# A change to a kernel

A Trainium2 kernel in Tile. Each change is traced through the code before it is run; then its result is given, and at the end why.

## The inputs

From the reference program:

~~~python
D_MODEL = 1024
BATCH = 1
SEQ = 1024
DEPTH = 1
DEC_BATCH = 1
DEC_SEQ = 1024
PAST_LEN = 128
D_MIX = D_MODEL
MLA_HEADS = 4
NOPE_DIM = 128
ROPE_DIM = 64
V_DIM = 128
QK_DIM = NOPE_DIM + ROPE_DIM
Q_LORA = 256
KV_LORA = 128
ROPE_THETA = 10000.0
Q_BLOCK = 128
MLA_WIDTH = MLA_HEADS * V_DIM
FOURIER_WIDTH = D_MIX - MLA_WIDTH
F_GROUPS = 8
F_GROUP_DIM = FOURIER_WIDTH // F_GROUPS
D_IN = Q_LORA + KV_LORA + ROPE_DIM + FOURIER_WIDTH
D_FF = int(math.ceil(8 * D_MODEL / 3 / 256) * 256)
N_MOD = 6
EPS = 1e-6
kernel_name = "hybrid_mla_fnet_adaln_encoder"
_drawn_inputs = setup_inputs
def setup_inputs(seed: int = 0) -> dict:
    key = jax.random.key(seed)
    ks = jax.random.split(key, 24)
    f32 = jnp.float32
    def nrm(k, shape, fan_in, mult=1.0):
        return jax.random.normal(k, shape, f32) * (mult * fan_in ** -0.5)
    def gain(k, shape):
        return 1.0 + 0.05 * jax.random.normal(k, shape, f32)
    return {
        "x_prompt": jax.random.normal(ks[0], (BATCH, SEQ, D_MODEL), f32),
        "x_sample": jax.random.normal(ks[1], (DEC_BATCH, DEC_SEQ, D_MODEL), f32),
        "c_prompt": jax.random.normal(ks[2], (BATCH, D_MODEL), f32),
        "c_sample": jax.random.normal(ks[3], (DEC_BATCH, D_MODEL), f32),
        "w_ada": nrm(ks[4], (DEPTH, D_MODEL, N_MOD * D_MODEL), D_MODEL, 0.5),
        "b_ada": 0.02 * jax.random.normal(ks[5], (DEPTH, N_MOD * D_MODEL), f32),
        "g_mix": gain(ks[6], (DEPTH, D_MODEL)),
        "w_in": nrm(ks[7], (DEPTH, D_MODEL, D_IN), D_MODEL),
        "g_q_lat": gain(ks[8], (DEPTH, Q_LORA)),
        "w_uq": nrm(ks[9], (DEPTH, Q_LORA, MLA_HEADS * QK_DIM), Q_LORA),
        "g_kv_lat": gain(ks[10], (DEPTH, KV_LORA)),
        "w_ukv": nrm(ks[11], (DEPTH, KV_LORA, MLA_HEADS * (NOPE_DIM + V_DIM)), KV_LORA),
        "w_four": nrm(ks[12], (DEPTH, F_GROUPS, F_GROUP_DIM, F_GROUP_DIM), F_GROUP_DIM),
        "w_out": nrm(ks[13], (DEPTH, D_MIX, D_MODEL), D_MIX),
        "g_ffn": gain(ks[14], (DEPTH, D_MODEL)),
        "w_gate": nrm(ks[15], (DEPTH, D_MODEL, D_FF), D_MODEL),
        "w_up": nrm(ks[16], (DEPTH, D_MODEL, D_FF), D_MODEL),
        "w_down": nrm(ks[17], (DEPTH, D_FF, D_MODEL), D_FF),
        "g_final": gain(ks[18], (D_MODEL,)),
    }
def setup_inputs(seed=0):
    import zlib
    import numpy as np
    out = dict(_drawn_inputs(seed))
    spreads = {}
    factors = {'b_ada': 2.799,
     'g_mix': 6.41,
     'g_q_lat': 8.0,
     'w_uq': 3.144,
     'g_kv_lat': 8.0,
     'g_ffn': 3.898}
    for name, (base, spread) in spreads.items():
        noise = np.random.default_rng([zlib.crc32(name.encode()), seed]).standard_normal(out[name].shape)
        drawn = base * np.exp(spread * noise) if base else spread * noise
        out[name] = __import__('jax').numpy.asarray(drawn.astype(out[name].dtype))
    for name, factor in factors.items():
        out[name] = (out[name] * factor).astype(out[name].dtype)
    return out
~~~

## The kernel

This version passes the check below. Parts that the changes do not touch are left out, as marked.

~~~python
# ... lines 1 to 4 stand in the diff
import concourse.bass as bass
import concourse.tile as tile
from concourse import mybir
from concourse.masks import make_identity
from concourse._compat import with_exitstack
F32 = mybir.dt.float32
F32R = mybir.dt.float32r
BF16 = mybir.dt.bfloat16
AF = mybir.ActivationFunctionType
# ... lines 14 to 17 left out
P = 128
# ... lines 19 to 26 left out
KVL = 128
# ... lines 28 to 46 left out
def hybrid_encoder_kernel(ctx: ExitStack, tc: tile.TileContext, a: dict):
    nc = tc.nc
    here = {}
    def rd(t):
        return t.bitcast(F32)
    def split(hi, lo, src):
        here["a"] = nc.scalar.copy(hi, src).ins
        here["v"] = nc.vector.tensor_tensor(out=lo, in0=src, in1=rd(hi), op=ALU.subtract).ins
# ... lines 55 to 57 left out
    def chained(f, *args):
        with tc.issue_after(here["pe"]):
            return f(*args)
    def behind():
        st = ExitStack()
        st.enter_context(tc.issue_after(here["a"]))
        st.enter_context(tc.issue_after(here["v"]))
        return st
    def mm3(out, lh, ll, rh, rl, first, last, cont=False):
        nc.tensor.matmul(out, lh, rh, start=first, stop=False, skip_group_check=cont)
        nc.tensor.matmul(out, lh, rl, start=False, stop=False, skip_group_check=cont)
        here["pe"] = nc.tensor.matmul(out, ll, rh, start=False, stop=last, skip_group_check=cont).ins
    const = ctx.enter_context(tc.tile_pool(name="const", bufs=1))
    tiny = ctx.enter_context(tc.tile_pool(name="tiny", bufs=4))
    dram = ctx.enter_context(tc.tile_pool(name="dram", bufs=1, space=DRAM))
# ... lines 73 to 80 left out
    def rstd(ms, n, rest=None):
        v = tiny.tile([P, 4], F32, name="rs_v")[:, :n]
        y = tiny.tile([P, 4], F32, name="rs_y")[:, :n]
        w = tiny.tile([P, 4], F32, name="rs_w")[:, :n]
        r = tiny.tile([P, 4], F32, name="rs_r")[:, :n]
        if rest is None:
            nc.gpsimd.tensor_scalar(out=v, in0=ms, scalar1=EPS, scalar2=None, op0=ALU.add)
        else:
            nc.gpsimd.tensor_tensor(out=v, in0=ms, in1=rest, op=ALU.add)
# ... lines 90 to 92 left out
        nc.gpsimd.tensor_scalar(out=w, in0=w, scalar1=-0.5, scalar2=1.5, op0=ALU.mult, op1=ALU.add)
        here["p"] = here["rs"] = nc.gpsimd.tensor_tensor(out=r, in0=w, in1=y, op=ALU.mult).ins
# ... lines 95 to 116 left out
    def sub(out, x, y, eng):
        return eng.tensor_tensor(out=out, in0=x, in1=y, op=ALU.subtract).ins
    def add(out, x, y, eng):
        return eng.tensor_tensor(out=out, in0=x, in1=y, op=ALU.add).ins
    def rows(j, u):
        return slice(512 * u + P * j, 512 * u + P * j + P)
    def mod_vecs(mr, bank, bT, gT, bcol, gi, sv, shv):
        pt = bank().rearrange("p (a b) -> p a b", a=4)
        for c in range(4):
            nc.tensor.transpose(pt[:, c, :], mr[:, c * P : (c + 1) * P], ident)
        for s in range(2):
            for j in range(2):
                nc.vector.tensor_tensor(
                    out=shv[s][:, 4 * j : 4 * j + 4], in0=pt[:, :, 32 * j + s],
                    in1=bT[:, bcol + 4 * j : bcol + 4 * j + 4], op=ALU.add)
                nc.vector.tensor_tensor(
                    out=sv[s][:, 4 * j : 4 * j + 4], in0=pt[:, :, 64 + 32 * j + s],
                    in1=bT[:, bcol + 8 + 4 * j : bcol + 12 + 4 * j], op=ALU.add)
            nc.vector.scalar_tensor_tensor(out=sv[s], in0=sv[s], scalar=1.0, in1=gT[:, gi, :], op0=ALU.add, op1=ALU.mult)
    zpool = ExitStack()
    zp = zpool.enter_context(tc.tile_pool(name="zp", bufs=1, side="right", reuse_waits="tile"))
# ... lines 138 to 144 left out
    with ExitStack() as st:
        p1b = st.enter_context(ExitStack())
        w2 = p1b.enter_context(tc.tile_pool(name="p1b", bufs=1, side="right", reuse_waits="tile"))
        w = st.enter_context(tc.tile_pool(name="p1", bufs=1, reuse_waits="tile"))
        pp = st.enter_context(tc.tile_pool(name="p1_ps", bufs=8, space=PSUM, reuse_waits="tile"))
        def bank():
            return pp.tile([P, 512], F32, tag="b", name="bank")
# ... lines 152 to 179 left out
        def mod_mm(key, c, wt):
            if c == 0:
                mods[key] = bank()
            for j in range(4):
                here["pe"] = nc.tensor.matmul(
                    mods[key][32 * j : 32 * j + 32, :], scT[:, c, :], wt[:, j, :], start=(c == 0), stop=(c == NC - 1)).ins
# ... lines 186 to 197 left out
        def fold_q(h, wukT, wuqT, gkvr):
# ... lines 199 to 201 left out
            ps = bank()[:, : 2 * P].rearrange("p (a b) -> p a b", a=2)
            for c in range(2):
                here["pe"] = nc.tensor.matmul(ps[:, c, :], wuqT[:, h, c * P : (c + 1) * P], wukT[:, h, :], start=True, stop=True).ins
            for c in range(2):
                nc.vector.scalar_tensor_tensor(
                    out=wq[:, c, h * P : (h + 1) * P], in0=ps[:, c, :], scalar=gq[:, c : c + 1], in1=gkvr,
# ... lines 208 to 213 left out
        def fold_out(h, wo2, wuvT, gq):
            for g in range(2):
                gs = slice(512 * g, 512 * g + 512)
                ps = bank()
                nc.tensor.matmul(ps, wuvT[:, h, :], wo2[:, h % 2, gs], start=True, stop=True)
                so = stile("so") if g == 0 else w.tile([P, 512], F32, tag="gah0", name="so")
                with tc.issue_after(here["lat"]):
                    nc.vector.tensor_scalar(out=so, in0=ps, scalar1=gq[:, 2:3], scalar2=None, op0=ALU.mult)
# ... lines 222 to 228 left out
        def small_weights():
            w4 = w.tile([P, 4, 2, GD], F32, tag="gah0", name="w4")
            nc.sync.dma_start(w4, a["w4"])
            for b in range(2):
                pr = slice(64 * b, 64 * b + 64)
                for k, op in enumerate((ALU.add, ALU.subtract)):
# ... lines 235 to 239 left out
        def extras():
# ... lines 241 to 257 left out
            for h in range(HEADS):
# ... lines 259 to 261 left out
                if h == 0:
# ... lines 263 to 265 left out
                    add(mr, mr, bga, nc.vector)
# ... lines 267 to 269 left out
            for g in range(2):
# ... lines 271 to 276 left out
                for c in range(4):
                    k, i = c // 2, c % 2
                    ps = bank()
                    for q in range(2):
                        nc.tensor.matmul(ps[64 * q : 64 * q + 64, :], lw[:, 2 * i + q, 64 * k : 64 * k + 64], wo4[i][:, q, gs],
                                         start=True, stop=True)
                    for s in range(2):
                        so = stile("so")
                        with tc.issue_after(here["lat"]):
                            nc.vector.tensor_tensor(out=so, in0=ps, in1=ga[s], op=ALU.mult)
# ... lines 287 to 300 left out
        def prep_wcs(i, wf):
            ps = bank().rearrange("p (a b) -> p a b", a=4)
            for p in range(4):
                nc.tensor.matmul(ps[:, p, :], wf[p // 2][:, p % 2, (i % 2) * P : (i % 2 + 1) * P], c2, start=True, stop=True)
            h, l = [t[:, NCS * i : NCS * i + 2 * NZC].rearrange("p (k c) -> p k c", k=2)[:, :, :NCOS].rearrange(
                "p k (a b) -> p k a b", a=4) for t in wcs_f]
            split(h, l, ps.rearrange("p a (k b) -> p k a b", k=2))
            v = ps[:, :, 64:128:32].unsqueeze(1).broadcast_to([P, 3, 4, 2])
# ... lines 309 to 318 left out
        def norm_sq(k):
            if ("x", k) not in st1:
                x_load(k)
            ms = tiny.tile([P, 2], F32, name="ms")
            xt = st1["x", k]
            for u in range(2):
                t = xt[u]
                jk = w.tile([P, D], BF16, tag="junk", name="junk", bufs=1)
                here["a"] = nc.scalar.activation(jk, t, AF.Square, scale=1.0 / 32.0, accum_out=ms[:, u : u + 1]).ins
            with tc.issue_after(here["rope"]) if "rope" in here else ExitStack():
# ... lines 329 to 332 left out
        def norm_x(k):
            r, xt = st1.pop(("r", k)), st1["x", k]
            with tc.issue_after(here["lat"]) if "lat" in here else ExitStack():
                for u in range(2):
                    here["v"] = nc.vector.tensor_scalar(out=xt[u], in0=xt[u], scalar1=r[:, u : u + 1], scalar2=None, op0=ALU.mult).ins
# ... lines 338 to 340 left out
        def flip_t(k, g):
# ... lines 342 to 346 left out
            pt = bank().rearrange("p (c u t) -> p c u t", c=2, u=2)
            for c in range(2):
                for u in range(2):
                    cc = 2 * g + c
                    here["pe"] = nc.tensor.transpose(pt[:, c, u, :], xt[u][:, cc * P : (cc + 1) * P], ident).ins
            st1["pt", k, g] = pt
        def flip_s(k, g):
            s, j = pairs[k]
            hf, pt = st1["hf", k], st1.pop(("pt", k, g))
            for c in range(2):
                cc = 2 * g + c
                sc, sh = s1[s][:, cc : cc + 1], sh1[s][:, cc : cc + 1]
                if k < 2 and c == 1:
                    nc.vector.tensor_scalar(out=hf[:, cc], in0=pt[:, c], scalar1=sc, scalar2=sh, op0=ALU.mult, op1=ALU.add)
                else:
                    nc.scalar.activation(hf[:, cc], pt[:, c], AF.Identity, bias=sh, scale=sc)
            gs = slice(2 * g, 2 * g + 2)
            split(st1["hh", k][:, gs], st1["hl", k][:, gs], hf[:, gs])
        def evenodd(k, i):
# ... lines 366 to 369 left out
            for g in range(2):
                gs = slice(4 * g, 4 * g + 4)
                nc.gpsimd.tensor_tensor(out=f[:, gs], in0=hf[:, gs, 0, :], in1=hf[:, gs, 1, :], op=(ALU.add, ALU.subtract)[i])
                split(fh[:, gs], fl[:, gs], f[:, gs])
            st1["eo", k, i] = (fh, fl)
        def evenodd_part(k, b):
# ... lines 376 to 382 left out
            for i in range(2):
                fs = slice(4 * (b % 2) + 2 * i, 4 * (b % 2) + 2 * i + 2)
                nc.gpsimd.tensor_tensor(out=f[:, fs], in0=hf[:, gs, 0, :], in1=hf[:, gs, 1, :], op=(ALU.add, ALU.subtract)[i])
# ... lines 386 to 395 left out
        def zproj(k, u):
            pz = bank()
            z_mm(k, u, pz, range(NC))
            z_out(k, (u,), (pz,))
        def z_sq(pz, mz):
            jk = w.tile([P, D], BF16, tag="junk", name="junk", bufs=1)
            nc.scalar.activation(jk[:, :QL], pz[:, :QL], AF.Square, scale=1.0 / 16.0, accum_out=mz[:, 0:1])
            here["sq"] = nc.scalar.activation(jk[:, QL : QL + KVL], pz[:, QL : QL + KVL], AF.Square,
                                              scale=1.0 / math.sqrt(KVL), accum_out=mz[:, 1:2]).ins
        def z_out(k, us, pzs):
            mz = tiny.tile([P, 4], F32, name="mz")[:, : 2 * len(us)]
# ... lines 407 to 411 left out
        def z_rest(k, u, pz, rz):
# ... lines 413 to 420 left out
            for d in range(2):
                here["rope"] = nc.gpsimd.tensor_tensor(out=sk[:, 384 + 64 * d : 448 + 64 * d], in0=t1[:, :64], in1=t1[:, 64:],
                                                       op=ALU.add).ins
            nc.vector.tensor_scalar(out=sk[:, :QL], in0=pz[:, :QL], scalar1=rz[:, 0:1], scalar2=None, op0=ALU.mult)
            here["lat"] = nc.vector.tensor_scalar(out=sk[:, QL : QL + KVL], in0=pz[:, QL : QL + KVL], scalar1=rz[:, 1:2],
                                                  scalar2=None, op0=ALU.mult).ins
            kv = w.tile([P, 2, KVL], F32R, tag="kv", name="kv", bufs=2)
            split(kv[:, 0, :], kv[:, 1, :], sk[:, QL : QL + KVL])
            for i in range(2):
                nc.sync.dma_start(ckv_d[s][i][:, ti, :], rd(kv[:, i, :]))
            st1["sk", k, u] = sk
        def latents(k, u):
# ... lines 433 to 435 left out
            pl = bank()
# ... lines 437 to 441 left out
            for i, t in enumerate((lh, ll)):
                nc.sync.dma_start(lat_d[s][i][:, :, ti * P : ti * P + P], rd(t).rearrange("p (a b) -> p a b", a=4))
        def f_mm(eo, i, pc, cs):
            n0, n1 = ((0, NZC), (NZC, NCS))[i]
            for c in cs:
                mm3(pc[:, : n1 - n0], eo[0][:, c, :], eo[1][:, c, :], wcs_h[:, c, n0:n1], wcs_l[:, c, n0:n1],
                    c == 0, c == NC - 1)
        def fourier_in(k, i):
            pc = bank()
            f_mm(st1["eo", k, i], i, pc, range(NC))
            f_out(k, i, pc)
        def f_out(k, i, pc):
# ... lines 454 to 458 left out
            z, v = (zc, zs)[i][s], pc[:, : n1 - n0]
            if j % 2 == 0:
                if (i, j) == (1, 0):
                    nc.scalar.activation(z[:, j, :], v, AF.Copy, scale=cmask[:, 7:8])
                else:
                    nc.scalar.copy(z[:, j, :], v)
            else:
                add(z[:, j, :], z[:, j - 1, :], v, nc.vector)
# ... lines 467 to 469 left out
                else:
                    sub(z[:, j - 1, :], z[:, j - 1, :], v, nc.vector)
            if i == 1 and j == 0:
                for k in range(2):
                    nc.vector.tensor_copy(zoc[k][:, :, 2 * s : 2 * s + 2], rd(eo[k][:, :, 0:2]))
            if i == 1 and j == 0 and s == 1:
                po = bank()
# ... lines 477 to 487 left out
        def block_mm(b, wt):
            pm = bank()[:, :P]
            for c in range(NC):
                for j in range(4):
                    here["pe"] = nc.tensor.matmul(pm[32 * j : 32 * j + 32, :], scT[:, c, :], wt[c // 4][:, c % 4, P * j : P * j + P],
                                     start=(c == 0), stop=(c == NC - 1)).ins
            mr = stile("modrow")[:, :P]
            with tc.issue_after(here["v"]):
                nc.vector.tensor_copy(mr, pm)
            return mr
        def block_vecs(b, mr):
            pt = bank()[:, :P]
            here["pe"] = nc.tensor.transpose(pt, mr, ident).ins
            bs = slice(2 * b, 2 * b + 2)
            v = pt.rearrange("p (k j t) -> p k t j", k=2, j=2)
            nc.vector.tensor_tensor(out=s1b[:, :, bs], in0=v[:, 1, 0:2, :],
                                    in1=b1[:, bs].unsqueeze(1).broadcast_to([P, 2, 2]), op=ALU.add)
            nc.vector.tensor_tensor(out=sh1b[:, :, bs], in0=v[:, 0, 0:2, :],
                                    in1=bT[:, bs].unsqueeze(1).broadcast_to([P, 2, 2]), op=ALU.add)
# ... lines 507 to 533 left out
        def spin(n):
            t = bank()[:, :P]
            for _ in range(n):
                here["pe"] = nc.tensor.matmul(t, ident, ident, start=True, stop=True).ins
# ... lines 538 to 541 left out
        nc.vector.tensor_scalar(out=b1, in0=bT[:, NC : 2 * NC], scalar1=1.0, scalar2=None, op0=ALU.add)
# ... lines 543 to 547 left out
        pz = [bank() for _ in range(2)]
        pc = [bank() for _ in range(2)]
        def zb(b, u):
            chained(z_mm, 0, u, pz[u], range(2 * b, 2 * b + 2))
        def fb(b, i):
            chained(f_mm, st1["eo", 0][i], i, pc[i], range(2 * b, 2 * b + 2))
        for b in range(4):
# ... lines 555 to 579 left out
            if b == 1:
                next(more)
# ... lines 582 to 672 left out
        wr = P2.enter_context(tc.tile_pool(name="praw", bufs=1, side="right", reuse_waits="tile"))
# ... lines 674 to 690 left out
            return wr.tile([P, NT], F32, tag="raw", name=name, bufs=5)
# ... lines 692 to 695 left out
                raws[k, c] = raw_tile("raw")
                nc.sync.dma_start(raws[k, c][:, :n], a["tcos" if k == 0 else "tsin"][:, c, :])
        raws[2, 0] = raw_tile("raw")
# ... lines 699 to 706 left out
    S = {}
    def add_x(i):
# ... lines 709 to 711 left out
        pc = tiny.tile([P, 1], F32, name="pc")
        place = nc.gpsimd.tensor_tensor(out=pc, in0=S["rr"], in1=S["rr"], op=ALU.add).ins
        with tc.issue_after(place):
            nc.gpsimd.dma_start(fo_d[s][bs, gs], xs[s][bs, gs], accum_op=ALU.add)
    def half(name):
# ... lines 717 to 723 left out
        S[s] = (lat, ckv)
# ... lines 725 to 735 left out
    def rope_q(s, b, u, bankf):
# ... lines 737 to 743 left out
        t1 = half("qt1").rearrange("p (k h r) -> p k h r", k=2, h=HEADS)
# ... lines 745 to 749 left out
        here["p"] = nc.gpsimd.tensor_tensor(out=t1[:, 0], in0=t1[:, 0], in1=t1[:, 1], op=ALU.add).ins
# ... lines 751 to 753 left out
        nc.vector.tensor_tensor(out=lo, in0=t1[:, 0], in1=rd(hi), op=ALU.subtract)
        S["sk", s, b, u] = sk
    def rope_flip(s, b, u, pt):
# ... lines 757 to 760 left out
        nc.scalar.copy(qp, rd(pt))
# ... lines 762 to 771 left out
    def stage3_loads():
        wq_h = e.tile([P, 2, 768], F32R, name="wq_h")
        wq_l = e.tile([P, 2, 768], F32R, name="wq_l")
        half("hv")
# ... lines 776 to 790 left out
    with ExitStack() as st:
        early = st.enter_context(ExitStack())
        wa = early.enter_context(tc.tile_pool(name="p2a", bufs=1, reuse_waits="tile"))
        w = st.enter_context(tc.tile_pool(name="p2", bufs=1, side="right", reuse_waits="tile"))
        pp = st.enter_context(tc.tile_pool(name="p2_ps", bufs=8, space=PSUM, reuse_waits="tile"))
        def bank2():
            return pp.tile([P, 512], F32, tag="b", name="bank")
# ... lines 798 to 805 left out
        def nyq_split():
# ... lines 807 to 809 left out
            for i in range(2):
                nc.vector.tensor_copy(zno[i], rd(zn[i][:, 0, :]))
# ... lines 812 to 814 left out
        def dft(s):
# ... lines 816 to 842 left out
            def nyq_out():
# ... lines 844 to 846 left out
                bh = tiny.tile([P, 2], F32R, tag="pc", name="nybh")
                bl = tiny.tile([P, 2], F32, tag="pc", name="nybl")
                for t, h, l, v in ((nyt[:m, :256], ah[:m, :256], al[:m, :256], pe[2][:m, :256]),
# ... lines 850 to 852 left out
                    nc.scalar.activation(l, v, AF.Copy, scale=cmask[:m, 1:2])
                    nc.vector.scalar_tensor_tensor(out=t, in0=rd(h), scalar=cmask[:m, 0:1], in1=l, op0=ALU.mult, op1=ALU.add)
# ... lines 855 to 875 left out
        def prep_wm(s, g):
            gs = slice(512 * g, 512 * g + 512)
            wm = [w.tile([P, 4, 512], F32R, tag=f"wm{g}{i}", name=f"wm{g}{i}", bufs=1) for i in range(2)]
            for c in range(4):
                raw = raw_tile("wraw")[:, :512]
                nc.sync.dma_start(raw, wm_d[s][:, c, gs])
                if c < 2:
                    split(wm[0][:, c, :], wm[1][:, c, :], raw)
                else:
                    nc.scalar.activation(wm[0][:, c, :], raw, AF.Copy, scale=cmask[:, 6:7])
                    nc.vector.scalar_tensor_tensor(out=wm[1][:, c, :], in0=raw, scalar=cmask[:, 6:7],
                                                   in1=rd(wm[0][:, c, :]), op0=ALU.mult, op1=ALU.subtract)
# ... lines 888 to 893 left out
            nc.scalar.activation(wnr, wnr, AF.Copy, scale=cmask[:, 3 + 2 * s : 4 + 2 * s])
            nc.vector.scalar_tensor_tensor(out=wn, in0=rd(wnh), scalar=cmask[:, 2 + 2 * s : 3 + 2 * s], in1=wnr,
                                           op0=ALU.mult, op1=ALU.add)
            wms[s, g] = (wm, wn)
        def fourier_out(s, ABn, j, g):
# ... lines 899 to 911 left out
            sub(ed[0], ea, pb, nc.vector)
            add(ed[1], ea, pb, nc.vector)
# ... lines 914 to 938 left out
        def mod2(c):
            if c == 0:
                chunks["ps"] = bank2()
            wt = chunks.pop(c)
            for j in range(4):
                nc.tensor.matmul(chunks["ps"][32 * j : 32 * j + 32, :], scT[:, c, :], wt[:, j, :],
# ... lines 945 to 952 left out
        for s in range(2):
            for n in range(8):
# ... lines 955 to 969 left out
                if s == 1 and n == 0:
                    mod_vecs(mr, bank2, bT, gT, 24, 1, s2, sh2)
                    early.close()
                    E3 = ExitStack()
                    e = E3.enter_context(tc.tile_pool(name="p3e", bufs=1, side="left", reuse_waits="tile"))
                    wq_h, wq_l, rc, rs = stage3_loads()
                    with tc.issue_after(here["a"]):
                        nc.scalar.activation(tiny.tile([P, 1], F32, tag="pc", name="warm"), cmask[:, 0:1], AF.Exp)
            if s == 0:
                mr = wa.tile([P, 512], F32, name="modrow2")
                nc.vector.tensor_copy(mr, chunks.pop("ps"))
# ... lines 981 to 985 left out
    tail = ExitStack()
    tl = tail.enter_context(tc.tile_pool(name="p4", bufs=1, side="right", reuse_waits="tile"))
    tl_ps = tail.enter_context(tc.tile_pool(name="p4_ps", bufs=1, space=PSUM, side="right", reuse_waits="tile"))
# ... lines 989 to 998 left out
    def out_proj(s, b, u, g):
# ... lines 1000 to 1005 left out
        here["v"] = nc.vector.tensor_tensor(out=x2[:, gs], in0=x2[:, gs], in1=pm, op=ALU.add).ins
    def norm2(s, b, u, pool, later=False):
        r0 = (2 * b + u) * P
        x2 = S.pop(("x2", s, b, u))
        (nc.gpsimd if (s, b) == (1, 2) else nc.sync).dma_start(x2_d[s][r0 : r0 + P, :], x2)
        ms = tiny.tile([P, 2], F32, name="ms2")
        xn = pool.tile([P, D], F32, tag="xn", name="xn", bufs=1)
        sq = nc.scalar.activation(xn, x2, AF.Square, scale=1.0 / 32.0, accum_out=ms[:, 0:1]).ins
        r = rstd(ms[:, 0:1], 1)
        S["xn", s, b, u] = xn
        def scale():
            here["n"] = sq, nc.vector.tensor_scalar(out=xn, in0=x2, scalar1=r[:, 0:1], scalar2=None, op0=ALU.mult).ins
        if later:
            S["scale"] = scale
        else:
            scale()
    def flip_h(s, b, u):
        r0 = (2 * b + u) * P
        xn = S.pop(("xn", s, b, u))
        for g in range(2):
# ... lines 1026 to 1029 left out
            for c in range(4):
                cc = 4 * g + c
                nc.scalar.activation(ht[:, c, :], pt[:, c, :], AF.Identity,
                                     bias=sh2[s][:, cc : cc + 1], scale=s2[s][:, cc : cc + 1])
            nc.sync.dma_start(h2_d[s][:, 4 * g : 4 * g + 4, r0 : r0 + P], ht)
    def out_step(s, b, i):
        if i in (9, 11):
            out_load(s, b, i // 2 - 4)
        if i in (10, 12, 15, 16):
            n = (10, 12, 15, 16).index(i)
            out_proj(s, b, n // 2, n % 2)
        if i in (12, 16):
            norm2(s, b, i // 4 - 3, tl, True)
        if i in (14, 19):
            flip_h(s, b, int(i == 19))
    with ExitStack() as st:
        w = st.enter_context(tc.tile_pool(name="p3", bufs=1, side="right", reuse_waits="tile"))
        pp = st.enter_context(tc.tile_pool(name="p3_ps", bufs=1, space=PSUM, reuse_waits="tile"))
        st.enter_context(E3)
        def score_bank():
            return pp.tile([P, N], F32, tag="s", name="ps_s", bufs=2)
        def scores(s, b, h, u):
# ... lines 1052 to 1054 left out
            ps = score_bank() if u == 0 else S.pop("ps")
            for g in range(2):
                gs = slice(512 * g, 512 * g + 512)
                o = ps[:, gs]
# ... lines 1059 to 1062 left out
            if u == 0:
                pn, qn = score_bank(), S["qp", s, b, 1]
                for g in range(2):
                    gs = slice(512 * g, 512 * g + 512)
                    nc.tensor.matmul(ps[:, gs], qp[:64, h, :], lat[1][:64, 1, gs], start=False, stop=True)
                    nc.tensor.matmul(pn[:, gs], qn[64:, h, :], lat[1][64:, 1, gs], start=True, stop=False)
                S["ps"] = pn
            mx = tiny.tile([P, 1], F32, name="mx")
            nb = tiny.tile([P, 1], F32, name="nb")
            sm = tiny.tile([P, 1], F32, name="sm")
            rr = tiny.tile([P, 1], F32, name="rr")
            nc.vector.tensor_reduce(out=mx, in_=ps, axis=AX.X, op=ALU.max)
            here["nb"] = nc.vector.tensor_scalar(out=nb, in0=mx, scalar1=-SCALE, scalar2=None, op0=ALU.mult).ins
            p = w.tile([P, N], F32, tag="p", name="p", bufs=3)
            here["exp"] = nc.scalar.activation(p, ps, AF.Exp, bias=nb, scale=SCALE, accum_out=sm).ins
            nc.vector.reciprocal(rr, sm)
            nc.vector.tensor_scalar(out=p, in0=p, scalar1=rr[:, 0:1], scalar2=None, op0=ALU.mult)
            S["p", s, b, h, u] = p
            S["rr"] = rr
# ... lines 1082 to 1109 left out
        def comb_h(s, c):
# ... lines 1111 to 1115 left out
            with tc.issue_after(here["p"]):
                add(B[:, 0, :], a21, a22, nc.gpsimd)
                sub(B[:, 2, :], a11, a21, nc.gpsimd)
            def rest():
                with tc.issue_after(here["p"]):
                    sub(B[:, 1, :], B[:, 0, :], a11, nc.gpsimd)
                    sub(B[:, 3, :], a12, B[:, 1, :], nc.gpsimd)
                    nc.gpsimd.dma_start(hc_d[s][:, c], B)
            S["comb"] = rest
        def wv_load(s, g):
            gs = slice(512 * g, 512 * g + 512)
            raw4 = (w if s == 0 else e).tile([P, 4, 512], F32, tag=f"lat{1 - s}{g}", name="wvr4")
            for h in range(HEADS):
                raw = raw4[:, h, :]
                nc.sync.dma_start(raw, wo_d[:, h, gs])
                S["wv", h, g] = raw
        def wv_gate(i):
            raw = S["wv", i % 4, i // 4]
            pc = tiny.tile([P, 1], F32, name="pc")
            place = nc.gpsimd.tensor_tensor(out=pc, in0=S["rr"], in1=S["rr"], op=ALU.add).ins
            with tc.issue_after(place):
                nc.gpsimd.tensor_tensor(out=raw, in0=raw, in1=S["ga"], op=ALU.mult)
        def wv_split(i):
            h, g = i % 4, i // 4
            gs = slice(512 * g, 512 * g + 512)
            with tc.issue_after(here["nb"]), tc.issue_after(here["exp"]):
# ... lines 1142 to 1161 left out
        for k in range(nit + 4):
            if k >= nit:
# ... lines 1164 to 1166 left out
                if i == 1:
                    norm2(1, 2, 0, tl)
                    S["tail", 5], S["tail", 6] = here["n"]
            if k < nit:
                s, b, h, u = items[k]
                scores(s, b, h, u)
                later = S.pop("scale", None)
                if later and u == 0:
                    with tc.issue_after(here["nb"]):
                        later()
                if k == nit - 1:
                    with tc.issue_after(here["exp"]):
                        nc.scalar.activation(tiny.tile([P, 1], F32, tag="pc", name="warm"), cmask[:, 0:1], AF.Silu)
# ... lines 1180 to 1190 left out
                if u == 1 and k + 1 < nit:
                    absorb_q(*items[k + 1][:3], gbank)
                    if later:
                        with tc.issue_after(here["v"]):
# ... lines 1195 to 1208 left out
    with ExitStack() as st:
        w = st.enter_context(tc.tile_pool(name="p5", bufs=1, reuse_waits="tile"))
# ... lines 1211 to 1215 left out
        def prep_h(H, s, n):
            raw = {}
            def load(i):
# ... lines 1219 to 1221 left out
                if HSTAGE[s][i] is None:
                    raw[k] = [val() for _ in range(4)]
                    for c in range(4):
                        nc.sync.dma_start(raw[k][c], src[:, c, :])
                else:
# ... lines 1227 to 1229 left out
                    raw[k] = t
# ... lines 1231 to 1241 left out
            for i, k in enumerate(HK):
                H[k] = [quad(f"H{k}{j}", F32R) for j in range(2)]
                for c in range(0, 4, n):
                    if HSTAGE[s][i] is None:
                        for cc in range(c, c + n):
                            split(H[k][0][:, cc, :], H[k][1][:, cc, :], raw[k][cc])
                    else:
                        split(H[k][0][:, c : c + n, :], H[k][1][:, c : c + n, :], raw[k][:, c : c + n, :])
                    if c + n == 4:
                        raw.pop(k)
# ... lines 1252 to 1262 left out
        def sums_w(b, out, eng):
            b11, b21, b12, b22 = b
            t3, t2, t4 = (out(i) for i in range(3))
            sub(t3, b22, b12, eng)
            sub(b12, b12, b11, eng)
            sub(t2, b22, b12, eng)
            here["s"] = sub(t4, b21, t2, eng)
            return [b11, t2, b21, t3, b12, t4, b22]
        def norm3(u, jk=None):
            x2 = S.pop(("x2", 1, 3, u))
            nc.gpsimd.dma_start(x2_d[1][(6 + u) * P : (7 + u) * P, :], x2)
            ms = tiny.tile([P, 2], F32, name="ms2")
            if jk is None:
                jk = tl.tile([P, D], BF16, tag="ht", name="jk", bufs=2)
            nc.scalar.activation(jk, x2, AF.Square, scale=1.0 / 32.0, accum_out=ms[:, 0:1])
            r = rstd(ms[:, 0:1], 1)
            xn = S["xn", 1, 3, u]
            def scale():
                nc.vector.tensor_scalar(out=xn, in0=x2, scalar1=r[:, 0:1], scalar2=None, op0=ALU.mult)
            if u == 0:
                scale()
            else:
                S["scale"] = scale
        def flip2(b, xn, bankf, hts):
            for g in range(4):
# ... lines 1288 to 1292 left out
                for c in range(2):
                    cc = 2 * g + c
                    nc.scalar.activation(ht[:, c, :], pt[:, c].rearrange("p u t -> p (u t)"), AF.Identity,
                                         bias=sh2[1][:, cc : cc + 1], scale=s2[1][:, cc : cc + 1])
                nc.sync.dma_start(h2_d[1][:, 2 * g : 2 * g + 2, 256 * b : 256 * b + 256], ht)
        H = {}
        xb = tail.enter_context(tc.tile_pool(name="p4x", bufs=1, side="right", reuse_waits="tile"))
        prep = prep_h(H, 0, 2)
        next(prep)
        r, wc = S.pop("rgu"), quad("H41")
        after_a, after_v = S.pop("tail")
        with tc.issue_after(after_a), tc.issue_after(after_v):
            next(prep)
            next(prep)
            first(here["a"], S.pop(("tail", 5)))
            first(here["v"], S.pop(("tail", 6)))
            first(here["v"], S.pop(("tail", 2)))
            first(here["v"], S["tail", 4])
            first(here["a"], S.pop(("tail", 7)))
        with tc.issue_after(S.pop(("tail", 4))):
            w0 = sums_w([r[:, 0, :512], r[:, 0, 512:], r[:, 1, :512], r[:, 1, 512:]], lambda i: wc[:, i, :], nc.vector)
            first(here["s"], S["tail", 3])
            with tc.issue_after(S.pop(("tail", 3))):
                next(prep)
# ... lines 1317 to 1329 stand in the diff
                fw = [tl.tile([P, 2, 512], F32R, tag=f"o{i}", name=f"fw{i}", bufs=3) for i in range(2)]
                for i in range(2):
                    split(fw[0][:, i, :], fw[1][:, i, :], w0[i])
            prep_step((2, 0, 1, 0)[n])
            if n == 2:
                hts = quad("H40")
                chained(flip2, 2, [S.pop(("xn", 1, 2, u)) for u in range(2)], lambda: tbank("pht").rearrange("p a b -> p (a b)"),
                        lambda g: hts[:, g, :])
                hts = None
        tail.close()
        tail.close()
        w5 = st.enter_context(tc.tile_pool(name="p5b", bufs=1, side="right", reuse_waits="tile"))
        pp = st.enter_context(tc.tile_pool(name="p5_ps", bufs=8, space=PSUM, reuse_waits="tile"))
        def bank():
            return pp.tile([P, 512], F32, tag="b", name="bank")
        def val():
            return w5.tile([P, 512], F32, tag="v", name="val", bufs=VALS)
# ... lines 1347 to 1355 left out
        order = [fi + half * (NF // 2) for fi in range(NF // 2) for half in range(2)]
        pending = []
        for s in range(2):
            def combos(n, first=False):
                f = order[n]
                if first and n == 1:
                    b = [val() for _ in range(4)]
# ... lines 1363 to 1365 left out
                r = w.tile([P, 2, 1024], F32, tag=f"X{n % 2}", name="rgu", bufs=1)
                for i in range(2):
                    nc.sync.dma_start(r[:, i, :], a["wgu"][i, f])
                return sums_w([r[:, 0, :512], r[:, 0, 512:], r[:, 1, :512], r[:, 1, 512:]], lambda i: val(), nc.vector if n == 0 or (s == 1 and n == 1) else nc.gpsimd)
            def comb_h(s, c):
                a11, a21, a12, a22 = (val() for _ in range(4))
                for t, e, u in ((a11, 0, 0), (a21, 0, 1), (a12, 4, 0), (a22, 4, 1)):
                    nc.sync.dma_start(t, h2_d[s][:, c + e, 512 * u : 512 * u + 512])
                sb = val()
                add(a22, a21, a22, nc.gpsimd)
                sub(sb, a22, a11, nc.gpsimd)
                sub(a21, a11, a21, nc.gpsimd)
# ... lines 1378 to 1383 stand in the diff
                nc.sync.dma_start(b1, wd_[f * P : f * P + P, :].rearrange("p (a b) -> p a b", a=2))
                r2 = slice((f + NF // 2) * P, (f + NF // 2) * P + P)
                b21 = val()
                nc.sync.dma_start(b21, wd_[r2, :512])
                b22 = val()
# ... lines 1389 to 1395 stand in the diff
                sub(b12, b22, b12, nc.gpsimd)
                nc.gpsimd.dma_start(t_d[3, f], b12)
                sub(b21, b21, t2, nc.gpsimd)
                nc.gpsimd.dma_start(t_d[0, f], b21)
            def prod(ps, k, wt, first):
                wh, wl = wt
                for c in range(4):
                    cs = slice(c * P, c * P + P)
                    mm3(ps, wh[:, cs], wl[:, cs], H[k][0][:, c, :], H[k][1][:, c, :], first and c == 0, c == 3, not first)
            def store_s(k, fi, v, eng):
                eng.dma_start(s_d[s][k, fi], v)
            def put_s(fi, A):
# ... lines 1408 to 1411 left out
                v1 = val()
                add(v1, a21, a22, nc.gpsimd)
                store_s(4, fi, v1, nc.gpsimd)
                sub(a21, a11, a21, nc.gpsimd)
                store_s(6, fi, a21, nc.gpsimd)
                v2 = val()
                sub(v2, v1, a11, nc.gpsimd)
                store_s(5, fi, v2, nc.gpsimd)
                v4 = val()
                sub(v4, a12, v2, nc.gpsimd)
                store_s(2, fi, v4, nc.gpsimd)
            if s == 0:
                wts = [(fw[0][:, i, :], fw[1][:, i, :]) for i in range(2)]
                fw = None
                next(prep, None)
# ... lines 1427 to 1430 left out
            for n, f in enumerate(order):
# ... lines 1432 to 1441 left out
                def step(j, ps, k, first, src=src):
                    prod(ps, k, cur[j], first)
# ... lines 1444 to 1447 left out
                    with ExitStack() as after:
                        if j == 1:
                            after.enter_context(tc.issue_after(here["p1"]))
# ... lines 1451 to 1453 left out
                    if s == 0 and n == 1 and j == 2:
                        flip2(3, [S.pop(("xn", 1, 3, u)) for u in range(2)], bank, lambda g: val())
                def then(j, src=src):
                    if not opening:
                        if pending and j in (1, 3):
                            with tc.issue_after(here["u"]):
                                pending.pop(0)()
                        return
                    if j == 0:
                        with tc.issue_after(here["p1"]):
                            got = {2: hl(w0[2])}
                            S["wl2"] = here["v"]
                            got.update((i, hl(w0[i])) for i in (3, 5, 6, 4))
                            cur.extend(got[i] for i in range(2, 7))
                            w0.clear()
                            norm3(1, S.pop("jk3").bitcast(BF16))
                    elif j < 4:
                        if j == 1:
                            first(S.pop("wl2"), here["u"])
# ... lines 1473 to 1481 stand in the diff
                        nxt.extend(hl(v) for v in S["w1"][:2])
                x, y, z = bank(), bank(), bank()
                step(0, x, 0, True)
                p1 = val()
                here["p1"] = nc.scalar.copy(p1, x).ins
                then(0)
                step(1, y, 5, True)
                u2 = val()
                here["u"] = add(u2, y, p1, nc.vector)
                then(1)
                step(2, x, 1, False)
                sg = val()
                nc.scalar.activation(sg, x, AF.Silu)
                then(2)
                step(3, y, 6, False)
                u3 = val()
# ... lines 1498 to 1505 stand in the diff
                nc.vector.tensor_tensor(out=u3, in0=p1, in1=u3, op=ALU.mult)
                step(6, z, 2, False)
                add(u2, z, u2, nc.vector)
                nc.vector.tensor_tensor(out=u2, in0=sg, in1=u2, op=ALU.mult)
                then(6)
                A[0, n % 2] = u2
                A[1, n % 2] = u3
                if n % 2 == 1:
# ... lines 1514 to 1525 left out
            def prep_last():
                tags = ("H00", "H01", "H50", "H51", "H10", "H11", "H60", "H61", "H40", "H41", "H30")
                raw = {}
                def load(f):
                    raw[f] = quad(("H21", "H31")[f % 2])
                    nc.sync.dma_start(raw[f][:, 0, :], s_d[1][2, f])
                    nc.sync.dma_start(raw[f][:, 1, :], bsrc(2, f))
                load(0)
                for f, tag in enumerate(tags):
# ... lines 1535 to 1538 left out
                    for i in range(2):
                        split(q[:, 2 * i, :], q[:, 2 * i + 1, :], raw[f][:, i, :])
                        if i == 0:
                            yield
                    raw.pop(f)
                    held.append(q)
                    yield
            if s == 1:
                H.clear()
            prep1 = prep_h(Hn, 1, 1) if s == 0 else prep_last()
            def put_next(f):
                next(prep1, None)
            wd = a["w_down"]
            def bsrc(k, f):
# ... lines 1553 to 1563 stand in the diff
                    bh, bl = hl(raw[:, 1, :])
                    for t in range(4):
                        tt = slice(t * P, t * P + P)
                        mm3(ps[t], ah[:, tt], al[:, tt], bh, bl, first and f == 0, last and f == NF // 2 - 1, not first)
                    if hook is not None:
                        hook(f)
            def resid(v, t, g, ps):
                gs = slice(512 * g[1], 512 * g[1] + 512)
                r0 = 512 * g[0] + P * t
                xr = val()
                nc.sync.dma_start(xr, x2_d[s][r0 : r0 + P, gs])
                nc.vector.tensor_tensor(out=v, in0=(v if ps is None else ps), in1=ga[:, gs], op=ALU.mult)
                add(v, v, xr, nc.gpsimd)
            m, me = {}, {}
            def first_squares(half, t, v):
                m[half, t] = tiny.tile([P, 2], F32, name=f"ms_{half}")
                me[half, t] = tiny.tile([P, 1], F32, name=f"me_{half}")
                jk = val()
                nc.scalar.activation(jk, v, AF.Square, scale=1.0 / 32.0, accum_out=m[half, t][:, 0:1])
                nc.gpsimd.tensor_scalar(out=me[half, t], in0=m[half, t][:, 0:1], scalar1=EPS, scalar2=None, op0=ALU.add)
            def last_part(half, t, v, g, ps, z, m=m, me=me, ga=ga):
                nc.vector.tensor_tensor(out=z, in0=ps, in1=ga[:, 512 * g : 512 * g + 512], op=ALU.mult)
                add(v, v, z, nc.vector)
                nc.scalar.activation(z, v, AF.Square, scale=1.0 / 32.0, accum_out=m[half, t][:, 1:2])
                return rstd(m[half, t][:, 1:2], 1, me[half, t])
            def rows_out(v0, v1, half, g, ps, s=s, last_part=last_part):
                rr = {}
                def scale(t):
                    for j, v in enumerate((v0[t], v1[t])):
                        nc.vector.scalar_tensor_tensor(out=v, in0=v, scalar=rr[t][:, 0:1], in1=gf[:, 512 * j : 512 * j + 512],
                                                       op0=ALU.mult, op1=ALU.mult)
                def store(t):
                    r0 = 512 * half + P * t
# ... lines 1597 to 1611 stand in the diff
                        also(f)
                    if todo:
                        with behind():
                            todo.pop(0)()
                return at
            X = [bank() for _ in range(4)]
            Y = [bank() for _ in range(4)]
            prod2(X, 0, True, True)
            p1 = [val() for _ in range(4)]
            for t in range(4):
                nc.scalar.copy(p1[t], X[t])
            prod2(Y, 5, True, True, put_next)
            u2 = [val() for _ in range(4)]
            for t in range(4):
                add(u2[t], Y[t], p1[t], nc.vector)
            prod2(X, 1, False, True, put_next)
            c11 = [val() for _ in range(4)]
            for t in range(4):
                resid(c11[t], t, (0, 0), X[t])
            prod2(Y, 6, False, True, put_next)
            u3 = [val() for _ in range(4)]
            for t in range(4):
                add(u3[t], Y[t], p1[t], nc.vector)
            Z = [bank() for _ in range(4)]
# ... lines 1636 to 1638 left out
            def early1(t):
                add(u3[t], Z[t], u3[t], nc.vector)
                resid(u3[t], t, (1, 1), None)
            def early2(t):
                first_squares(1, t, u3[t])
                if s == 1:
                    nc.vector.tensor_tensor(out=c11[t], in0=c11[t], in1=gf[:, :512], op=ALU.mult)
            prod2(Z, 4, True, True, hooks([functools.partial(early0, t) for t in range(4)]
                                          + [functools.partial(resid, p1[t], t, (1, 0), None) for t in range(4)],
                                          put_next if s == 1 else None))
            for _ in prep1:
                pass
            prod2(Y, 3, False, True, hooks([functools.partial(early1, t) for t in range(4)]
                                           + [functools.partial(early2, t) for t in range(4)]))
            steps = rows_out(p1, u3, 1, 0, Y)
            if s == 1:
                ext = quad("H20")
                for t in range(4):
# ... lines 1657 to 1663 stand in the diff
                    for g, v in enumerate((c11[t], u2[t])):
                        nc.vector.tensor_scalar(out=v, in0=v, scalar1=r[:, 0:1], scalar2=None, op0=ALU.mult)
                        nc.sync.dma_start(ys[1][P * t : P * t + P, 512 * g : 512 * g + 512], v)
                break
            def first_combos(f):
                if f == NF // 2 - 2:
                    S["w0"] = combos(0)
            prod2(Z, 2, False, True, hooks(steps, first_combos))
            first_w = [hl(v) for v in S.pop("w0")]
            pending = rows_out(c11, u2, 0, 1, Z)
            X = Y = Z = None
            H = Hn
# ... lines 1676 to 1759 left out
def kernel(**inputs):
    import concourse.bacc as _bacc
    import concourse.tile as _tile
    from concourse.bass_utils import run_bass_kernel_spmd as _run
# ... lines 1764 to 1775 left out
~~~

## The check

Each version is built for the chip and then run in the instruction-level simulator with its race detector on. The run must end, and the outputs must be finite and agree with the reference within bounds. A version can fail by a data race, a semaphore race, a deadlock, NaN or inf, wrong values, a read of memory that it has not written, or a refusal by the build. The simulator fills memory that was never written with NaN and refuses most reads of bytes that still belong to an earlier tile. Tile gives a tile its slot at its first write; tiles of one tag take their slots in the order in which the code first writes them, while other ready work may be reordered; a deadlock over slots is found when the kernel is built.

## Change 1, to the kernel above

~~~diff
--- before.py
+++ after.py
@@ -1,4 +1,5 @@
 import functools
+import itertools
 import math
 from contextlib import ExitStack
 import numpy as np
@@ -1317,13 +1318,16 @@
                 next(prep)
         S["jk3"] = wc[:, 3, :]
         r = wc = None
-        norm2(1, 2, 1, xb)
+        norm2(1, 2, 1, xb, True)
         def prep_step(n):
             with tc.issue_after(here["v"]):
                 for _ in range(n):
                     next(prep, None)
         for n in range(4):
             out_proj(1, 3, n // 2, n % 2)
+            if n == 0:
+                with tc.issue_after(here["v"]):
+                    S.pop("scale")()
             if n == 1:
                 norm3(0)
             if n == 2:
@@ -1378,6 +1382,13 @@
                 sub(a12, a12, sb, nc.gpsimd)
                 for i, t in enumerate((a22, sb, a21, a12)):
                     nc.gpsimd.dma_start(hc_d[s][:, c, i, :], t)
+            def placed(f):
+                st = ExitStack()
+                if f == 0:
+                    pc = tiny.tile([P, 1], F32, name="pc")
+                    last = rd(H[2][1][:, 3, 0:1])
+                    st.enter_context(tc.issue_after(nc.gpsimd.tensor_tensor(out=pc, in0=last, in1=last, op=ALU.add).ins))
+                return st
             def down_combos(f):
                 wd_ = a["w_down"]
                 b1 = w5.tile([P, 2, 512], F32, tag="ga", name="tdb", bufs=1)
@@ -1389,7 +1400,8 @@
                 nc.sync.dma_start(b22, wd_[r2, 512:])
                 t2 = val()
                 b11, b12 = b1[:, 0, :], b1[:, 1, :]
-                sub(b11, b12, b11, nc.gpsimd)
+                with placed(f):
+                    sub(b11, b12, b11, nc.gpsimd)
                 nc.gpsimd.dma_start(t_d[1, f], b11)
                 sub(t2, b22, b11, nc.gpsimd)
                 nc.gpsimd.dma_start(t_d[2, f], t2)
@@ -1473,9 +1485,9 @@
                         with tc.issue_after(here["u"]), behind():
                             for _ in range(2):
                                 next(prep, None)
-                            if j == 3:
-                                S.pop("scale")()
                     elif j == 4:
+                        with tc.issue_after(here["u"]):
+                            S.pop("scale")()
                         with tc.issue_after(here["v"]):
                             S["w1"] = sums_w(src, lambda i: val(), nc.vector)
                     elif j == 6:
@@ -1498,8 +1510,9 @@
                 here["u"] = add(u3, y, p1, nc.vector)
                 then(3)
                 step(4, z, 4, True)
-                add(u3, z, u3, nc.vector)
+                here["u"] = add(u3, z, u3, nc.vector)
                 then(4)
+                y = bank()
                 step(5, y, 3, False)
                 add(p1, y, p1, nc.vector)
                 nc.scalar.activation(p1, p1, AF.Silu)
@@ -1553,11 +1566,12 @@
                 r1 = slice(f * P, f * P + P)
                 r2 = slice((f + NF // 2) * P, (f + NF // 2) * P + P)
                 return {0: wd[r1, :512], 1: wd[r2, :512], 2: wd[r2, 512:], 3: t_d[0, f], 4: t_d[1, f], 5: t_d[2, f], 6: t_d[3, f]}[k]
+            draws = [w.tile([P, 2, 2, 512], F32, tag=f"X{i}", name="draw", bufs=1) for i in range(2)]
+            place = itertools.count(3)
             def prod2(ps, k, first, last, hook=None):
                 for f in range(NF // 2):
-                    if f % 2 == 0:
-                        raw2 = w.tile([P, 2, 2, 512], F32, tag=f"X{f // 2 % 2}", name="draw", bufs=1)
-                    raw = raw2[:, f % 2]
+                    i = next(place) % 4
+                    raw = draws[i // 2][:, i % 2]
                     nc.sync.dma_start(raw[:, 0, :], s_d[s][k, f])
                     nc.sync.dma_start(raw[:, 1, :], bsrc(k, f))
                     ah, al = hl(raw[:, 0, :])
@@ -1597,15 +1611,14 @@
                     for j, v in enumerate((v0[t], v1[t])):
                         nc.sync.dma_start(ys[s][r0 : r0 + P, 512 * j : 512 * j + 512], v)
                     v0[t] = v1[t] = None
+                def sums(i):
+                    rr[i] = last_part(half, i, (v0, v1)[g][i], g, ps[i], val())
+                    ps[i] = None
                 def at(i):
-                    if 0 <= i - 3 < 4:
-                        store(i - 3)
-                    if 0 <= i - 2 < 4:
-                        scale(i - 2)
-                    if i < 4:
-                        rr[i] = last_part(half, i, (v0, v1)[g][i], g, ps[i], val())
-                        ps[i] = None
-                return [functools.partial(at, i) for i in range(7)]
+                    for f, ts in ((store, (4, 6, 8, 9)), (scale, (2, 4, 6, 7)), (sums, (0, 1, 3, 5))):
+                        if i in ts:
+                            f(ts.index(i))
+                return [functools.partial(at, i) for i in range(10)]
             def hooks(todo, also=None):
                 def at(f):
                     if also is not None:
@@ -1657,7 +1670,7 @@
                     tt = slice(t * P, t * P + P)
                     for f, q in enumerate(held):
                         mm3(Z[t], q[:, 0, tt], q[:, 1, tt], q[:, 2, :], q[:, 3, :], False, f == NF // 2 - 1, True)
-                        if steps and f % 3 == 2:
+                        if steps and f % 3 == 1:
                             steps.pop(0)()
                     r = last_part(0, t, u2[t], 1, Z[t], ext[:, t, :])
                     nc.vector.tensor_tensor(out=u2[t], in0=u2[t], in1=gf[:, 512:], op=ALU.mult)
~~~

### Trace

1. Hunks in order.
- `import itertools`: a name only.
- `norm2(1, 2, 1, xb, True)` with `S.pop("scale")()` after `out_proj(1, 3, 0, 0)`: one VectorE scaling of `xn` moves later. Touches `x2`, `xn`, `rs_r`.
- `placed(f)` and its use in `down_combos`: one GpSimd add into tiny `pc`, reading `H[2][1][:, 3, 0:1]`, before the first `sub`.
- `then`: the `norm3(1)` scaling moves from j = 3 to j = 4. `here["u"]` is also set by the `z` add.
- `y = bank()` before `step(5, y, 3, False)`: a new PSUM tile of tag `b`, 8 slots.
- `draws` and `place`: tags `X0` and `X1` are taken once per `s`, with a rotation over four places.
- `rows_out`: 10 steps instead of 7. In the held loop, `f % 3 == 1` replaces `f % 3 == 2`.

2. Deferred `norm2` scale. Could `S["scale"]` be missing or be overwritten? `norm2(..., True)` stores it, and it is popped at n = 0. The next write under that name is `norm3(1, ...)` in `then(0)`, and `norm3(0)` calls its own closure directly. `here["n"]` had already been read by `S["tail", 5], S["tail", 6] = here["n"]` for the earlier call. The reader of `xn` is `flip2(2, ...)` at n = 2, traced after the scaling at n = 0. The `rs_r` tag has four slots and only two are in flight. The lines that allocate and load `x2` are left out, so whether `x2` of (1,3,0) shares a slot with (1,2,1) cannot be told. The data order closes.

3. `placed`. Who writes `H[2][1][:, 3, :]`? The generator's `split(H[k][0]..., H[k][1]..., ...)` does, with the VectorE subtraction writing the low part. At n = 0, `step(6, z, 2, False)` already reads `H[2]`, so the tile is complete by the end of that trip. The call site of `down_combos` is left out. The operands are [128, 1] fp32 in SBUF, which is legal for GpSimd. The Trainium skill's GPSIMD page warns that consecutive Pool instructions are no barrier between cores. Here the next `sub` does not read `pc`, so nothing depends on that. Nothing fails on the printed lines.

4. `norm3(1)` scale at j = 4. Is it still before its reader? The reader is `flip2(3, ...)` at n = 1, j = 2, and the scaling is traced at n = 0, j = 4. `here["u"]` is then `add(u3, z, u3)`, an earlier VectorE instruction whose inputs are `step(4, z, 4, True)` and `u3`. Neither reads `xn`, so there is no cycle from that edge. `here["v"]` for the following `sums_w` is unaffected. Closed.

5. `y = bank()`. What did the old `y` hold at `step(5, y, 3, False)`? One trip by hand, through `step`, which calls `prod(ps, k, cur[j], first)`:
- j = 0: `step(0, x, 0, True)`, start on c = 0, so x = P0.
- j = 1: `step(1, y, 5, True)`, so y = P5, and u2 = P5 + p1.
- j = 2: `step(2, x, 1, False)`, so x = P0 + P1.
- j = 3: `step(3, y, 6, False)`, so y = P5 + P6, and u3 = y + p1.
- j = 4: `step(4, z, 4, True)`, so z = P4, and u3 += P4.
- j = 5 before the change: y = P5 + P6 + P3, and `add(p1, y, p1, nc.vector)` gives P0 + P5 + P6 + P3.
After the change the name `y` is bound to a fresh tile before j = 5. Nothing copies P5 + P6 into it.

6. Does the start flag save the fresh tile? `mm3(ps, ..., first and c == 0, c == 3, not first)` with `first` False gives `start=False` at c = 0, 1, 2, 3, twelve matmuls in all. The last argument is `skip_group_check=True`, so the group check is switched off for these matmuls. The Trainium skill's PSUM page says that a matmul without the first flag adds where the written bit is set and overwrites where it is clear, and that a group lacking that flag accumulates onto whatever earlier matmuls left.
- Bits clear: the bank ends as P3 alone, and P5 + P6 is missing.
- Bits set, as after an earlier full-width 512-column group in that slot: the bank ends as P3 plus a stale product.
Neither is P5 + P6 + P3. The wrong bank would hold the right contents only if its slot were the old `y` slot with bits and data intact. The old `y` is released after the `u3` add. A free-pool choice could in principle return that slot, but other free slots exist: only x, y and z are held out of eight. That coincidence cannot hold for 22 trips and two values of `s`.

7. Is the contribution needed? The down projection follows the same scheme on one tile: `prod2(Y, 5, True, ...)`, `prod2(Y, 6, False, ...)`, `prod2(Y, 3, False, ...)` with `Y` never rebound between. So the last block must carry P5 + P6 + P3. In the loop, p1 then passes `AF.Silu` and multiplies `u3`, so a whole gate quadrant of the hidden layer is altered for every f.

8. What form does it take? The result is read by VectorE only after TensorE has written the tile, so no VectorE read meets an unowned tile. The stale addend, where the bits are set, comes from finite earlier matmuls or transposes. Slots seen at n = 0 were used by the stage before. An accumulation onto another tile's bytes could instead be treated as a refused read, so G stays possible. With the written bits followed, finite wrong sums are the likelier result.

9. `draws`. D_FF = 2816, NF = 22, so `prod2` has 11 trips. For s = 0, seven calls give trips t = 0..76, with i = (3 + t) % 4.
- t = 0: i = 3, `draws[1][:, 1]`. t = 1: i = 0. t = 38: i = 1. t = 76: i = 3.
Does `combos(0)` on tag `X0` meet a live `draws[0]`? It is traced at f = 9 of the last call, t = 75, i = 2. Trip 76 uses i = 3. The last use of `draws[0]` is t = 74, i = 1, already traced. Closed. The DMA of trip t into a place waits for the readers of trip t − 4, a tracked overlap in one tile.

10. `rows_out`. sums run at 0, 1, 3, 5; scale at 2, 4, 6, 7; store at 4, 6, 8, 9. Each t is summed, scaled, then stored. Ten steps fit the 11 hooks. In the held loop, f = 1, 4, 7, 10 gives four pops per t, 16 in all, enough for ten. `rs_r` never needs more than four live. As `pending`, two pops per trip take five trips, so `val` slots stay held until n = 4. The value of `VALS` is left out, so slot pressure there is not settled.

11. Weighing. The fault met on every schedule is the rebinding of `y` in steps 5 to 7: P5 + P6 is lost and twelve matmuls accumulate without a start. Slot pressure in step 10 is only possible. The forecast is finite outputs far from the reference, with a refused stale read as the alternative form of the same fault.

Verdict before the run: it gives wrong values (chance of passing: 3 in 100).

### Result

The version read memory that it had not written, or went out of bounds.

~~~text
RuntimeError: Attempt to read data for psum tensor bank_8604 (id: 509) accessed memory that's potentially conflicting with
  - ps_s_8079 (line 1051, id: 485)
~~~

## Trying a fix

Steps 5 and 6 of the trace found this fault: `y = bank()` rebinds `y` before `step(5, y, 3, False)`. The refused `bank_8604` is likely that fresh tile, accumulated into without a start, and `ps_s_8079` is an earlier score tile on its bytes. The repair tried here keeps the old `y`.

~~~diff
--- before.py
+++ after.py
@@ -1513,5 +1513,4 @@
                 here["u"] = add(u3, z, u3, nc.vector)
                 then(4)
-                y = bank()
                 step(5, y, 3, False)
                 add(p1, y, p1, nc.vector)
~~~

Without the rebinding, `y` carries P5 + P6 into j = 5 and its group opens with the start flag at j = 1, so no tile is accumulated into unopened. The other hunks stay. What the first fault may have hidden is a fault in the left-out call of `down_combos`. That call shows no fault on printed lines, so a pass is likelier than not. Chance of passing: 77 in 100.

The patched version passed the check.

The run confirms that deleting `y = bank()` is enough for the check; the patched version was not run on a chip. The patch cures the fault. It gives up one line of the change: product 3 again goes into the old `y` bank instead of having a bank of its own. The other hunks passed together, and no run tested any of them alone. That the fresh tile is the one refused was marked likely, and the run bears it out.

## Why change 1 failed

The deciding rule is that most reads of bytes still belonging to an earlier tile are refused, and it comes from the check's text and the message. A matmul without a start adds to what the bank holds where the written bit is set, as the Trainium skill's PSUM page has it, so there it counts as a read. The message does not name the instruction, so the matmul is the likely reader.

Before the change, `step(1, y, 5, True)` had opened the same tile that `step(5, y, 3, False)` went on adding to.

On a chip. The fault would do harm there (not run): by the PSUM page the matmul overwrites or adds stale data, and by the code products 5 and 6 are missing from `p1` either way.

The trace in hindsight. Steps 5 to 7 reached the faulty line and the missing start. Step 8 went wrong, and step 11 and the verdict took over its ranking: it wrote "With the written bits followed, finite wrong sums are the likelier result". It did name a refused accumulation as possible, but ranked it below finite sums without a sufficient reason. The check's text says that most reads of bytes that still belong to an earlier tile are refused, and step 8 itself noted that the slots at n = 0 came from the stage before. With `start=False` from the first matmul, no write by the new tile precedes that read, so the refusal comes before any output can be compared. The printed text alone points to a refused read.

Step 6 stated that "only x, y and z are held out of eight". The printed lines do not establish that count, since other work also draws on `bank`, such as `flip2(3, ...)` at n = 1. The verdict did not need it. The counts in steps 9 and 10 (77 trips, i = 2 at t = 75, four pops per `t`) hold on recount, and the patched version passed with those hunks in place.

To carry over. When a change rebinds a PSUM name in the middle of an accumulation, check whether the next matmul has `start=True`. With either flag, the sums in the old tile do not reach the new one unless the code adds them. If the flag is not set, treat that matmul, where the written bits are set, as a read of the new tile's unwritten bytes, which this check refuses, before any values are compared, where those bytes still belong to an earlier tile.
